# Reordering the eight head units so that a differential-attention unit runs last, with the norm scales, weight buffers and pool sizes adapted to the new order

A Trainium2 kernel in Tile, reviewed for correctness before it was run.

## The reference

~~~python
import math
import jax
import jax.numpy as jnp
from jax import lax
import numpy as np
D_MODEL = 1024
BATCH = 1
SEQ = 2048
DEPTH = 1
DEC_BATCH = 8
DEC_SEQ = 16
PAST_LEN = 512
CHUNK = 64
Q_BLOCK = 128
N_HEADS_A = 4
HEAD_DIM_A = 64
WIDTH_A = N_HEADS_A * 2 * HEAD_DIM_A
N_HEADS_B = 8
HEAD_DIM_B = 64
WIDTH_B = N_HEADS_B * HEAD_DIM_B
IN_WIDTH = 4 * WIDTH_A + 4 * WIDTH_B + 2 * D_MODEL
ROPE_THETA = 10000.0
NORM_EPS = 1e-6
kernel_name = 'streaming_diff_stickbreak_hybrid'
def rms_norm(x, g):
    xf = x.astype(jnp.float32)
    y = xf * lax.rsqrt(jnp.mean(xf * xf, axis=-1, keepdims=True) + NORM_EPS)
    return (y * g.astype(jnp.float32)).astype(x.dtype)
def rope(x, pos):
    half = x.shape[-1] // 2
    inv = ROPE_THETA ** (-jnp.arange(half, dtype=jnp.float32) / half)
    ang = pos.astype(jnp.float32)[:, None] * inv[None, :]
    cos = jnp.cos(ang)[None, :, None, None, :]
    sin = jnp.sin(ang)[None, :, None, None, :]
    xf = x.astype(jnp.float32)
    x1, x2 = xf[..., :half], xf[..., half:]
    return jnp.concatenate([x1 * cos - x2 * sin, x2 * cos + x1 * sin], axis=-1).astype(x.dtype)
def adaln_modulate(x, c, norm_g, w_ada, b_ada):
    mod = c @ w_ada + b_ada
    shift, scale, gate = jnp.split(mod, 3, axis=-1)
    h = rms_norm(x, norm_g) * (1.0 + scale[:, None, :]) + shift[:, None, :]
    return h, gate[:, None, :]
def project_inputs(h, w_in, pos):
    b, s, _ = h.shape
    sizes = [WIDTH_A] * 4 + [WIDTH_B] * 4 + [D_MODEL] * 2
    idx = [int(i) for i in np.cumsum(sizes)[:-1]]
    qa, ka, va, za, qb, kb, vb, zb, ga, gb = jnp.split(h @ w_in, idx, axis=-1)
    qa = rope(qa.reshape(b, s, N_HEADS_A, 2, HEAD_DIM_A), pos)
    ka = rope(ka.reshape(b, s, N_HEADS_A, 2, HEAD_DIM_A), pos)
    va = va.reshape(b, s, N_HEADS_A, 2 * HEAD_DIM_A)
    qb = qb.reshape(b, s, N_HEADS_B, HEAD_DIM_B)
    kb = kb.reshape(b, s, N_HEADS_B, HEAD_DIM_B)
    vb = vb.reshape(b, s, N_HEADS_B, HEAD_DIM_B)
    return qa, ka, va, za, qb, kb, vb, zb, ga, gb
def diff_lambda(lq1, lk1, lq2, lk2, lam_init):
    f32 = jnp.float32
    return (jnp.exp(jnp.sum(lq1.astype(f32) * lk1.astype(f32)))
            - jnp.exp(jnp.sum(lq2.astype(f32) * lk2.astype(f32))) + lam_init)
def diff_attention(q, k, v, qpos, kpos, lam):
    s = jnp.einsum('bqhcd,bkhcd->bhcqk', q, k,
                   preferred_element_type=jnp.float32) * (HEAD_DIM_A ** -0.5)
    mask = (kpos // CHUNK)[None, :] <= (qpos // CHUNK)[:, None]
    p = jax.nn.softmax(jnp.where(mask, s, -jnp.inf), axis=-1)
    w = p[:, :, 0] - lam * p[:, :, 1]
    o = jnp.einsum('bhqk,bkhe->bqhe', w, v, preferred_element_type=jnp.float32)
    return o.astype(v.dtype)
def stick_breaking_attention(q, k, v, qpos, kpos):
    z = jnp.einsum('bqhd,bkhd->bhqk', q, k,
                   preferred_element_type=jnp.float32) * (HEAD_DIM_B ** -0.5)
    mask = kpos[None, :] < qpos[:, None]
    log_1m = jnp.where(mask, jax.nn.log_sigmoid(-z), 0.0)
    log_a = jax.nn.log_sigmoid(z) + lax.cumsum(log_1m, axis=3, reverse=True) - log_1m
    a = jnp.where(mask, jnp.exp(log_a), 0.0)
    o = jnp.einsum('bhqk,bkhd->bqhd', a, v, preferred_element_type=jnp.float32)
    return o.astype(v.dtype)
def merge_branches(oa, ob, za, zb, ga, gb, subln_g, lam_init, w_branch_a, w_branch_b, w_out):
    b, s = oa.shape[:2]
    oa = rms_norm(oa, subln_g) * (1.0 - lam_init)
    ya = (oa.reshape(b, s, WIDTH_A) * jax.nn.silu(za)) @ w_branch_a
    yb = (ob.reshape(b, s, WIDTH_B) * jax.nn.silu(zb)) @ w_branch_b
    return (jax.nn.sigmoid(ga) * ya + jax.nn.sigmoid(gb) * yb) @ w_out
def setup_inputs(seed: int = 0) -> dict:
    key = jax.random.key(seed)
    ks = jax.random.split(key, 24)
    f32 = jnp.float32
    nrm = lambda k, shape, s=1.0: (jax.random.normal(k, shape, f32) * s)
    return {
        'x_prompt': nrm(ks[0], (BATCH, SEQ, D_MODEL)),
        'x_sample': nrm(ks[1], (DEC_BATCH, DEC_SEQ, D_MODEL)),
        'c_prompt': nrm(ks[2], (BATCH, D_MODEL)),
        'c_sample': nrm(ks[3], (DEC_BATCH, D_MODEL)),
        'cache_a_k': nrm(ks[4], (DEPTH, DEC_BATCH, PAST_LEN, N_HEADS_A, 2, HEAD_DIM_A)),
        'cache_a_v': nrm(ks[5], (DEPTH, DEC_BATCH, PAST_LEN, N_HEADS_A, 2 * HEAD_DIM_A)),
        'cache_b_k': nrm(ks[6], (DEPTH, DEC_BATCH, PAST_LEN, N_HEADS_B, HEAD_DIM_B)),
        'cache_b_v': nrm(ks[7], (DEPTH, DEC_BATCH, PAST_LEN, N_HEADS_B, HEAD_DIM_B)),
        'norm_g': 1.0 + nrm(ks[8], (DEPTH, D_MODEL), 0.1),
        'w_ada': nrm(ks[9], (DEPTH, D_MODEL, 3 * D_MODEL), 0.5 * D_MODEL ** -0.5),
        'b_ada': nrm(ks[10], (DEPTH, 3 * D_MODEL), 0.02),
        'w_in': nrm(ks[11], (DEPTH, D_MODEL, IN_WIDTH), D_MODEL ** -0.5),
        'lambda_q1': nrm(ks[12], (DEPTH, HEAD_DIM_A), 0.1),
        'lambda_k1': nrm(ks[13], (DEPTH, HEAD_DIM_A), 0.1),
        'lambda_q2': nrm(ks[14], (DEPTH, HEAD_DIM_A), 0.1),
        'lambda_k2': nrm(ks[15], (DEPTH, HEAD_DIM_A), 0.1),
        'subln_g': 1.0 + nrm(ks[16], (DEPTH, 2 * HEAD_DIM_A), 0.1),
        'w_branch_a': nrm(ks[17], (DEPTH, WIDTH_A, D_MODEL), WIDTH_A ** -0.5),
        'w_branch_b': nrm(ks[18], (DEPTH, WIDTH_B, D_MODEL), WIDTH_B ** -0.5),
        'w_out': nrm(ks[19], (DEPTH, D_MODEL, D_MODEL), D_MODEL ** -0.5),
        'final_g': 1.0 + nrm(ks[20], (D_MODEL,), 0.1),
    }
def reference(x_prompt, x_sample, c_prompt, c_sample, cache_a_k, cache_a_v, cache_b_k, cache_b_v,
              norm_g, w_ada, b_ada, w_in, lambda_q1, lambda_k1, lambda_q2, lambda_k2, subln_g,
              w_branch_a, w_branch_b, w_out, final_g):
    bp, sp, _ = x_prompt.shape
    ns = x_sample.shape[1]
    past = cache_a_k.shape[2]
    pos_p = jnp.arange(sp, dtype=jnp.int32)
    pos_s = past + jnp.arange(ns, dtype=jnp.int32)
    kpos_s = jnp.arange(past + ns, dtype=jnp.int32)
    n_blocks = sp // Q_BLOCK
    xp, xs = x_prompt, x_sample
    pak, pav, pbk, pbv = [], [], [], []
    sak, sav, sbk, sbv = [], [], [], []
    for l in range(DEPTH):
        lam_init = 0.8 - 0.6 * math.exp(-0.3 * l)
        lam = diff_lambda(lambda_q1[l], lambda_k1[l], lambda_q2[l], lambda_k2[l], lam_init)
        h, gate = adaln_modulate(xp, c_prompt, norm_g[l], w_ada[l], b_ada[l])
        qa, ka, va, za, qb, kb, vb, zb, ga, gb = project_inputs(h, w_in[l], pos_p)
        def block(i):
            start = i * Q_BLOCK
            qpos = start + jnp.arange(Q_BLOCK, dtype=jnp.int32)
            oa_blk = diff_attention(lax.dynamic_slice_in_dim(qa, start, Q_BLOCK, axis=1),
                                    ka, va, qpos, pos_p, lam)
            ob_blk = stick_breaking_attention(lax.dynamic_slice_in_dim(qb, start, Q_BLOCK, axis=1),
                                              kb, vb, qpos, pos_p)
            return oa_blk, ob_blk
        oa, ob = lax.map(block, jnp.arange(n_blocks, dtype=jnp.int32))
        oa = jnp.moveaxis(oa, 0, 1).reshape(bp, sp, N_HEADS_A, 2 * HEAD_DIM_A)
        ob = jnp.moveaxis(ob, 0, 1).reshape(bp, sp, N_HEADS_B, HEAD_DIM_B)
        xp = xp + gate * merge_branches(oa, ob, za, zb, ga, gb, subln_g[l], lam_init,
                                        w_branch_a[l], w_branch_b[l], w_out[l])
        pak.append(ka)
        pav.append(va)
        pbk.append(kb)
        pbv.append(vb)
        h, gate = adaln_modulate(xs, c_sample, norm_g[l], w_ada[l], b_ada[l])
        qa, ka, va, za, qb, kb, vb, zb, ga, gb = project_inputs(h, w_in[l], pos_s)
        oa = diff_attention(qa, jnp.concatenate([cache_a_k[l], ka], axis=1),
                            jnp.concatenate([cache_a_v[l], va], axis=1), pos_s, kpos_s, lam)
        ob = stick_breaking_attention(qb, jnp.concatenate([cache_b_k[l], kb], axis=1),
                                      jnp.concatenate([cache_b_v[l], vb], axis=1), pos_s, kpos_s)
        xs = xs + gate * merge_branches(oa, ob, za, zb, ga, gb, subln_g[l], lam_init,
                                        w_branch_a[l], w_branch_b[l], w_out[l])
        sak.append(ka)
        sav.append(va)
        sbk.append(kb)
        sbv.append(vb)
    y_prompt = rms_norm(xp, final_g)
    y_sample = rms_norm(xs, final_g)
    return (y_prompt, y_sample,
            jnp.stack(pak), jnp.stack(pav), jnp.stack(pbk), jnp.stack(pbv),
            jnp.stack(sak), jnp.stack(sav), jnp.stack(sbk), jnp.stack(sbv))
_drawn_inputs = setup_inputs
def setup_inputs(seed=0):
    import zlib
    import numpy as np
    out = dict(_drawn_inputs(seed))
    spreads = {}
    factors = {'lambda_q1': 4.805,
     'lambda_q2': 200.0,
     'lambda_k2': 3.5,
     'subln_g': 3.066,
     'cache_b_k': 2.897}
    for name, (base, spread) in spreads.items():
        noise = np.random.default_rng([zlib.crc32(name.encode()), seed]).standard_normal(out[name].shape)
        drawn = base * np.exp(spread * noise) if base else spread * noise
        out[name] = jnp.asarray(drawn.astype(out[name].dtype))
    for name, factor in factors.items():
        out[name] = (out[name] * factor).astype(out[name].dtype)
    return out
~~~

## The kernel before

This version passed the check below.

Parts that the change does not touch are left out, as marked.

~~~python
import math
from contextlib import ExitStack
import numpy as np
import concourse.bass as bass
import concourse.tile as tile
from concourse import mybir
from concourse._compat import with_exitstack
F32 = mybir.dt.float32
F16 = mybir.dt.float16
BF16 = mybir.dt.bfloat16
I32 = mybir.dt.int32
AF = mybir.ActivationFunctionType
ALU = mybir.AluOpType
AX = mybir.AxisListType
NOSYNC = mybir.DependencyInfo(mybir.DependencyClass.NoSync, mybir.DependencyReason.DATA)
P = 128
D = 1024
KT = D // P
SEQ = 2048
NB = 8
NS = 16
PAST = 512
NT = SEQ // P
GROUPS = [(0, 512), (512, 512), (1024, 512), (1536, 512), (2048, 128)]
EPS = 1e-6
LAM_INIT = 0.8 - 0.6 * math.exp(-0.3 * 0)
NEG = -3.0e38
STICK = 14
SEG = 8
PV_LAG = 2
SC_BUFS = 6
V_LO, V_HI = 0.1, 1.0
W_READY = 10
W_FIRST = 12
WIDE_BUFS = 6
P0_AT = 1.0, 5.0
P0_STEPS = 7.0, 9.0, 10.0, 11.0, 12.0, 12.5, 13.0, 14.0
K_BUFS = 6
V_BUFS = 23
S_TILES = 13
S_PERIOD = 6
H_AT = 2
Q_BUFS = 6
TR_AFTER = 5
LEAD = 5.0
TILE_TIME = 0.6
SAMPLE_TIME = 0.3
GATES = [(u // 2 * 512, u % 2 * 512) for u in range(8)]
C_ROPE = 0
C_ID = C_ROPE + 17 * 96
C_MA = C_ID + 128
C_MB = C_MA + 64
C_MAS = C_MB + 128
C_MBS = C_MAS + 128
C_SEL = C_MBS + 128
C_N = C_SEL + 256
def shape_constants():
    half = 32
    inv = (10000.0 ** (-np.arange(half, dtype=np.float64) / half)).astype(np.float32)
    pos = np.concatenate([np.arange(SEQ), np.tile(PAST + np.arange(NS), NB)]).astype(np.float32)
    ang = (pos[:, None] * inv[None, :]).astype(np.float64)
    cos = np.cos(ang).astype(np.float32).reshape(17, P, half).transpose(1, 0, 2)
# ... lines 63 to 75 left out
def interleave(*streams):
    order = []
    for i, pieces in enumerate(streams):
        lo, hi = 0.0, 1.0
        if isinstance(pieces, tuple):
            pieces, lo, hi = pieces
        total = sum(cost for cost, _ in pieces) or 1.0
        done = 0.0
        for j, (cost, fn) in enumerate(pieces):
# ... lines 85 to 89 left out
def layer_kernel(ctx: ExitStack, tc: tile.TileContext, a: dict):
    nc = tc.nc
    V, S, G, T = nc.vector, nc.scalar, nc.gpsimd, nc.tensor
    load = nc.sync.dma_start
    last_table = [None]
    def act(**kw):
        i = S.activation(**kw)
        if last_table[0] is not None:
            tc.add_manual_dep(i.ins, last_table[0].ins.name, NOSYNC, reason="table order")
# ... lines 99 to 127 left out
    def y_rows(t):
        return y_p[t * P : (t + 1) * P, :] if t < NT else y_s
    def out_rows(name, t, lo, n):
        p, s = outs[name]
        return p[t * P : (t + 1) * P, lo : lo + n] if t < NT else s[:, lo : lo + n]
    dram = ctx.enter_context(tc.tile_pool(name="dram", bufs=1, space=bass.MemoryType.DRAM))
    hT_d = [dram.tile([P, w // P, 2, KT, P], F16, name=f"hT_d{g}") for g, (_, w) in enumerate(GROUPS)]
    o_d = [dram.tile([P, D], F32, name=f"o_d{t}") for t in range(NT + 1)]
    z_d = [dram.tile([P, D], F32, name=f"z_d{t}") for t in range(NT + 1)]
    g_d = [dram.tile([P, 2 * D], F32, name=f"g_d{t}") for t in range(NT + 1)]
    s_d = [dram.tile([P, 384], F32, name=f"s_d{u}") for u in range(8)]
    gate_d = dram.tile([9, D], F32, name="gate_d")
    con = ctx.enter_context(tc.tile_pool(name="con", bufs=1))
    ps = ctx.enter_context(tc.tile_pool(name="ps", bufs=2, space=bass.MemoryType.PSUM))
    tiny = ctx.enter_context(tc.tile_pool(name="tiny", bufs=6))
    unit = ctx.enter_context(tc.tile_pool(name="unit", bufs=2))
    c01 = ctx.enter_context(ExitStack())
    def buffers_of_4k(name, n):
        pool = ctx.enter_context(tc.tile_pool(name=name, bufs=1, side="right", reuse_waits="tile"))
        return [pool.tile([P, 1024], F32, name=f"{name}{i}") for i in range(n)]
    free = buffers_of_4k("wa", 8)
    hs = buffers_of_4k("hs", 3)
    kvp = c01.enter_context(tc.tile_pool(name="kvp", bufs=2))
    stg = c01.enter_context(tc.tile_pool(name="stg", bufs=2))
    BANKS = {"mm": 2, "s": 3, "t": 1, "o": 2}
    def bank(tag, dt=F32):
        return ps.tile([P, 512 if dt == F32 else 1024], dt, tag=tag, name=f"ps_{tag}", bufs=BANKS[tag])
    ident = con.tile([P, P], F32, name="ident")
    S.dma_start(out=ident, in_=a["shapes"][:, C_ID : C_ID + P])
    id16 = con.tile([P, P], F16, name="id16")
    V.tensor_copy(out=id16, in_=ident)
    idb = con.tile([P, P], BF16, name="idb")
    V.tensor_copy(out=idb, in_=ident)
    masks = con.tile([P, C_SEL - C_MA], BF16, name="masks")
# ... lines 162 to 165 left out
    ones = con.tile([P, P], F32, name="ones")
    V.memset(ones, 1.0)
    zero_t = con.tile([P, 1], F32, name="zero_t")
# ... lines 169 to 173 left out
    def scales(square, pool, name, n=1):
        tag = "sc" if n == 1 else f"sc{n}"
        kw = {} if n == 1 else dict(bufs=1)
        q = tiny.tile([P, n], F32, tag=tag + "_q", name="sc_q", **kw)
        V.tensor_scalar(out=q, in0=square, scalar1=2.0 ** -46, scalar2=None, op0=ALU.max)
        f = tiny.tile([P, n], I32, tag=tag + "_f", name="sc_f", **kw)
        V.tensor_scalar(out=f, in0=q.bitcast(I32), scalar1=24, scalar2=None, op0=ALU.logical_shift_right)
        e = tiny.tile([P, 2 * n], I32, tag=tag + "_e", name="sc_e", **kw)
        V.tensor_scalar(out=e[:, 0:n], in0=f, scalar1=-1.0, scalar2=204.0, op0=ALU.mult, op1=ALU.add)
        V.tensor_scalar(out=e[:, n : 2 * n], in0=f, scalar1=50.0, scalar2=None, op0=ALU.add)
        s = pool.tile([P, 2 * n], I32, tag=name, name=name)
        V.tensor_scalar(out=s, in0=e, scalar1=23, scalar2=None, op0=ALU.logical_shift_left)
        return s.bitcast(F32)
    def rsqrt(sums, n, width, pool, name):
        m, tag = (4, "rs") if n <= 4 else (n, f"rs{n}")
        kw = {} if n <= 4 else dict(bufs=1)
        q = tiny.tile([P, m], F32, tag=tag + "_q", name="rs_q", **kw)[:, 0:n]
        V.tensor_scalar(out=q, in0=sums, scalar1=1.0 / width, scalar2=EPS, op0=ALU.mult, op1=ALU.add)
        i = tiny.tile([P, m], I32, tag=tag + "_i", name="rs_i", **kw)[:, 0:n]
        V.tensor_scalar(out=i, in0=q.bitcast(I32), scalar1=1, scalar2=None, op0=ALU.logical_shift_right)
        y = pool.tile([P, m], I32, tag=name, name=name)[:, 0:n]
        V.tensor_scalar(out=y, in0=i, scalar1=-1.0, scalar2=1597463007.0, op0=ALU.mult, op1=ALU.add)
        y = y.bitcast(F32)
        t, w = (tiny.tile([P, m], F32, tag=tag + x, name="rs" + x, **kw)[:, 0:n] for x in ("_t", "_w"))
# ... lines 198 to 206 left out
    def rsqrt_one(sums, width, pool, name):
        c = tiny.tile([P, 4], F32, tag="r1", name="r1")
# ... lines 209 to 212 left out
        y = pool.tile([P, 1], I32, tag=name, name=name)
# ... lines 214 to 223 left out
    def sum_squares(src, n, dst, width=1024, scale=1.0):
        for i in range(0, n, width):
            junk = tiny.tile([P, width], F16, tag="junk", name="junk", bufs=1)
# ... lines 227 to 229 left out
    def add_up(acc, n):
        if n == 1:
            return acc[:, 0:1]
        col = tiny.tile([P, 1], F32, tag="col", name="col")
# ... lines 234 to 238 left out
        elif on is G:
            G.tensor_scalar(out=hi, in0=src, scalar1=s, scalar2=0.0, op0=ALU.mult, op1=ALU.add)
        else:
            V.tensor_scalar(out=hi, in0=src, scalar1=s, scalar2=None, op0=ALU.mult)
        V.scalar_tensor_tensor(out=lo, in0=src, scalar=s, in1=hi, op0=ALU.mult, op1=ALU.subtract)
    lam = con.tile([P, 1], F32, name="lam")
    ls_i = con.tile([P, 2], I32, name="ls_i")
    ls = ls_i.bitcast(F32)
    nlam = con.tile([P, 1], F32, name="nlam")
    g8 = con.tile([P, 1], F32, name="g8")
    nh2 = con.tile([P, 1], F32, name="nh2")
    sh_box = []
    units = [None] * 8
    def prepare_unit(u):
        h, kind = u // 2, u % 2
        U = dict(h=h, kind=kind, u=u, w=[], wg=[], bufs=[])
        units[u] = U
        raw = {}
        g0, gw = GATES[u]
        gk = 1024 // gw if gw else 0
        def fetch(name, k):
            raw[name, k] = b = free.pop(0)
            if name == "w":
                st = b.rearrange("p (k j n) -> p k j n", k=2, n=P)
                for i in range(2):
                    load(out=st[:, i, :, :], in_=w_in[:, k + i, :].rearrange("p (j n) -> p j n", n=512)[:, 4 * kind : 4 * kind + 4, h * P : (h + 1) * P])
            else:
                load(out=b.rearrange("p (k n) -> p k n", k=gk), in_=w_in[:, k : k + gk, 4096 + g0 : 4096 + g0 + gw])
        def norm(name, k, i):
            if k == 0:
                U[name + "acc"] = unit.tile([P, 4], F32, tag=name + "acc", name=name + "acc")
            fetch(name, k)
            sum_squares(raw[name, k], 1024, U[name + "acc"][:, i : i + 1])
        def bounds():
            fsq = total(add_up(U["wacc"], 4))
            U["sw"] = scales(fsq, unit, "sw")
            U["fsq"] = unit.tile([P, 1], F32, tag="fsq", name="fsq")
            V.tensor_copy(out=U["fsq"], in_=fsq)
        def bounds_g():
            U["sg"] = scales(total(add_up(U["gacc"], KT // gk)), unit, "sg")
        def split_to(name, k):
            b = free.pop(0)
            U["bufs"].append(b)
            free.append(raw[name, k])
            return raw[name, k], b.bitcast(F16)
        def cut(k):
# ... lines 285 to 289 left out
        def gate_cut(k):
            st, w = split_to("g", k)
            w = w.rearrange("p (k f n) -> p k f n", k=gk, f=2)
            split(w[:, :, 0, :], w[:, :, 1, :], st.rearrange("p (k n) -> p k n", k=gk), U["sg"][:, 0:1], S if k else G)
            U["wg"].append(w)
        pieces = [lambda k=k: norm("w", k, k // 2) for k in range(0, KT, 2)] + [bounds] + [lambda k=k: cut(k) for k in range(0, KT, 2)]
# ... lines 296 to 298 left out
    def finish_unit(u):
        U = units[u]
        sw, sh = U["sw"], sh_box[0]
        sc = con.tile([P, 7], F32, name=f"usc{u}")
        V.tensor_tensor(out=sc[:, 0:1], in0=U["fsq"], in1=nh2, op=ALU.mult)
        sq = scales(sc[:, 0:1], con, f"sq{u}")
        V.tensor_tensor(out=sc[:, 1:2], in0=sw[:, 1:2], in1=sh[:, 1:2], op=ALU.mult)
        V.tensor_tensor(out=sc[:, 2:3], in0=sc[:, 1:2], in1=sq[:, 0:1], op=ALU.mult)
# ... lines 307 to 310 left out
        else:
            V.tensor_scalar(out=sc[:, 5:6], in0=sq[:, 1:2], scalar1=2.0 ** -STICK, scalar2=None, op0=ALU.mult)
        if "sg" in U:
            V.tensor_tensor(out=sc[:, 6:7], in0=U["sg"][:, 1:2], in1=sh[:, 1:2], op=ALU.mult)
        U["sc"], U["sq"], U["k"], U["v"] = sc, sq, {}, {}
    wsums = con.tile([P, 16], F32, name="wsums")
    osums = con.tile([P, NT + 1, 4], F32, name="osums")
    qs = c01.enter_context(tc.tile_pool(name="qs", bufs=1))
    turns, wts = [0], [(c01.enter_context(tc.tile_pool(name="wta", bufs=1)), 3)]
    qbuf = [qs.tile([P, 2, 2, 2, 64], F16, name=f"qbuf{i}") for i in range(2)]
# ... lines 321 to 327 left out
    def project(U, t):
# ... lines 329 to 331 left out
        def start():
            if t in at_hand:
                box["h"] = at_hand.pop(t)
            else:
                if (U["u"], t) not in ahead:
                    fetch_h(U["u"], t)
                box["h"] = ahead.pop((U["u"], t))
            box["p"] = bank("mm")
            if kind == 0:
                box["r"] = stg.tile([P, 96], F32, tag="rope", name="rope")
# ... lines 342 to 353 left out
        def finish():
            p, s2, s = box["p"], sc[:, 2:3], sq[:, 0:1]
            pr = stg.tile([P, 512], F32, tag="pr", name="pr", bufs=3)
            first = P * kind if t < NT else 0
            S.activation(out=pr[:, first:512], in_=p[:, first:512], func=AF.Identity, scale=sc[:, 1:2])
            if t < NT:
                qb = qbuf[t % len(qbuf)]
                k16 = stg.tile([P, 2, 2, 64], F16, tag="k16", name="k16")
                vt = kvp.tile([P, 2, 2, 64], F16, tag="v", name="v", bufs=V_BUFS)
# ... lines 363 to 369 left out
            if kind == 0:
                cosT, sinT = box["r"][:, 0:32], box["r"][:, 32:96]
                x4 = pr[:, 0:256].rearrange("p (c f d) -> p c f d", c=4, f=2)
                rot = stg.tile([P, 256], F32, tag="rot", name="rot")
                r2 = stg.tile([P, 256], F32, tag="r2", name="r2", bufs=1)
# ... lines 375 to 380 left out
                if t < NT:
                    halves(vt, p[:, 256:384], s2)
                    query(rot[:, 0:128], s)
                    halves(k16, rot[:, 128:256], s)
            else:
                rot = pr
            if kind == 1 and t < NT:
                halves(vt, p[:, 256:384], s2)
                halves(k16, p[:, 128:256], s2)
                query(p[:, 0:128], s2)
            nk, nv = ("ak", "av") if kind == 0 else ("bk", "bv")
            load(out=out_rows(nk, t, h * P, P), in_=rot[:, 128:256])
# ... lines 393 to 398 left out
            else:
                U["v"][t] = vt
                U["q16", t], U["k16", t] = qb, k16
        g0, gw = GATES[U["u"]]
        per = 1024 // gw if gw else 0
        def gate_piece(n):
# ... lines 405 to 415 left out
    def transpose_qk(U, t):
# ... lines 417 to 425 left out
        if i == 0:
            U["k"][g] = kvp.tile([P, 2, 512], F16, tag="k", name="k", bufs=K_BUFS)
        U["q", t] = qst = stg.tile([P, 4, P], F16, tag="qst", name="qst", bufs=Q_BUFS)
# ... lines 429 to 435 left out
    def buffers(job, seg):
        if "p" not in seg:
            for x in "pn":
                if early_sc:
                    seg[x] = early_sc[job["t"] % 2 * 2 + "pn".index(x)]
                elif job["t"] == NT:
                    seg[x] = job["pool"].tile([P, 5 * P], F32, tag="dsc", name="dsc", bufs=4)
                else:
                    seg[x] = scp.tile([P, SEG * P + 4], F32, tag=x, name="sc_" + x, bufs=SC_BUFS)
    def evacuate(job, seg, c, p, lo, n, sc_pos, sc_neg, ch):
        buffers(job, seg)
        if job["U"]["kind"] == 0:
            if "mx" not in job:
                job["mx"] = tiny.tile([P, 2, 4], F32, tag="mx", name="mx")
# ... lines 450 to 457 left out
    def turn(job, seg, scale=None):
# ... lines 459 to 471 left out
        seg["wt"] = pool.tile([P, 2 * SEG, P], F16, tag="wt", name="wt", bufs=bufs)
        nc.sync.dma_start_transpose(out=seg["wt"][:, 0 : 2 * nb, :], in_=w16[:, 0 : 2 * nk])
    def softmax_pair(job):
        segs = job["segs"]
        nm = tiny.tile([P, 2], F32, tag="nm", name="nm")
        V.tensor_reduce(out=nm, in_=job["mx"][:, :, 0 : job["nch"]], axis=AX.X, op=ALU.max, negate=True)
        l = tiny.tile([P, 2, 2], F32, tag="l", name="l")
# ... lines 479 to 483 left out
        r = tiny.tile([P, 3], F32, tag="r", name="r")
# ... lines 485 to 498 left out
    def stick(seg, later, lo, n, src):
        nk = (seg["hi"] - seg["lo"]) * P
        dst = seg["n"]
        if lo + n == nk and later is None:
            first = 2.0 ** STICK
        else:
# ... lines 505 to 509 left out
    def stick_pair(job):
# ... lines 511 to 521 left out
        seg["wt"] = pool.tile([P, 2 * SEG, P], F16, tag="wt", name="wt", bufs=bufs)
# ... lines 523 to 528 left out
    def scores(U, t, jobs):
        sc, kind = U["sc"], U["kind"]
        nch = t // 4 + 1
        pair = kind == 1 and t < SEG // 2
        own = [new_job(U, t, c, t + 1) for c in range(1 if pair else 1 + kind)]
        jobs += own
        def chunk(c, ch):
# ... lines 536 to 541 left out
            T.matmul(p[:, 0:n], qst[:, c, :], kk[:, c, 0:n], start=True, stop=False)
            T.matmul(p[:, 0:n], qst[:, 2 + c, :], kk[:, c, 0:n], start=False, stop=not diag)
            if diag:
                m = mask_a if kind == 0 else mask_b
# ... lines 546 to 554 left out
            if kind == 0:
                if diag and c == 1:
                    softmax_pair(job)
                return
# ... lines 559 to 561 left out
            if ch * 4 == seg["lo"]:
                if later is not None:
                    stick_weights(job, later, None)
                if i == 0:
# ... lines 566 to 569 left out
    def natural(U, t, po, pool=stg):
        kind = U["kind"]
        o = pool.tile([P, P], F32, tag="o", name="o")
# ... lines 573 to 576 left out
        ob = pool.tile([P, P], F32, tag="ob", name="ob", bufs=1)
# ... lines 578 to 582 left out
    def store(U, t, o):
        ui = (U["h"] + 4 * U["kind"]) * P
        if U["kind"] == 0:
            sum_squares(o, P, osums[:, t, U["h"] : U["h"] + 1])
        load(out=o_d[t][:, ui : ui + P], in_=o)
    def pv_block(job, seg, po, wj, vt, first, last):
# ... lines 589 to 596 left out
    def pv_pair(job):
        U, t, seg = job["U"], job["t"], job["segs"][0]
        nb = seg["hi"]
        def block(c, j):
            if c == 0 and j == 0:
                U["po", t] = bank("o")
            po, wt, vt = U["po", t], seg["wt"], U["v"][j]
            T.matmul(po[:, c * P : (c + 1) * P], wt[:, 2 * nb * c + j, :], vt[:, c, :, :], start=(j == 0), stop=False)
            T.matmul(po[:, c * P : c * P + 64], wt[:, 2 * nb * c + nb + j, :], vt[:, c, 0, :], start=False, stop=(j == nb - 1))
            if c == 1 and j == nb - 1:
                store(U, t, natural(U, t, U.pop(("po", t))))
        return [(1.5, lambda c=c, j=j: block(c, j)) for c in range(2) for j in range(nb)]
    def pv(job):
        U, t, c = job["U"], job["t"], job["c"]
        if U["kind"] == 1 and t < SEG // 2:
            return pv_pair(job)
        segs = job["segs"] if U["kind"] == 0 else job["segs"][::-1]
        order = [(seg, j) for seg in segs for j in range(seg["hi"] - seg["lo"])]
        def block(i):
            seg, j = order[i]
            if i == 0 and (U["kind"] == 0 or c == 0):
                U["po", t] = bank("o")
            pv_block(job, seg, U["po", t], j, U["v"][seg["lo"] + j], i == 0, i == len(order) - 1)
            if i == len(order) - 1 and (U["kind"] == 0 or c == 1):
                store(U, t, natural(U, t, U.pop(("po", t))))
        return [(1.5, lambda i=i: block(i)) for i in range(len(order))]
    def sample(U, dec, fixed):
# ... lines 624 to 628 left out
        def fetch():
            box["s"] = sam = dec.tile([P, 384], F32, tag="dsam", name="dsam", bufs=2)
            load(out=sam, in_=s_d[U["u"]])
        def cache(name, i):
            tag, bufs = ("dk", 2) if name == nk else ("dv", 4)
            box[name, i] = kc = dec.tile([P, 8, P], F32, tag=tag, name=tag, bufs=bufs)
# ... lines 635 to 646 left out
        def keys(i, half):
            if half == 0:
                box["k", i] = dec.tile([P, 8, P], F32, tag="dks", name="dks", bufs=4)
# ... lines 650 to 653 left out
        def scores_all():
            box["jobs"] = [new_job(U, NT, c, 5, dec) for c in range(heads)]
            mask = mask_as if kind == 0 else mask_bs
            pn = bank("s")
# ... lines 658 to 688 left out
            pt = bank("t")
            T.transpose(pt[:, 0:P], w[:, 512:640], ident)
            S.copy(out=wn[:, c, :], in_=pt[:, 0:P])
        def values():
            po = bank("s")
            n = 128 // heads
            for c in range(heads):
                cols = slice(c * n, c * n + n)
                T.matmul(po[:, cols], wn[:, c, :], box["s"][:, 256 + c * n : 256 + c * n + n], start=True, stop=False)
                for r in range(2):
                    for j in range(4):
                        for i in range(4):
                            T.matmul(po[i * 32 : i * 32 + 32, cols], wz[c][:, j, 2 * i + r, :], box[nv, i][:, r * 4 + j, cols],
                                     start=False, stop=(r == 1 and j == 3))
            o = dec.tile([P, P], F32, tag="o", name="o", bufs=2)
            S.activation(out=o, in_=po[:, 0:P], func=AF.Identity, scale=box["jobs"][0]["r"] if kind == 0 else 2.0 ** -STICK)
            store(U, NT, o)
        def one(fn, *args):
            return (1.0, lambda: fn(*args))
        loads = [(nk, 0), (nk, 1), (nk, 2), (nk, 3), (nv, 0), (nv, 1), (nv, 2), (nv, 3)]
        steps = [[] for _ in range(13)]
        steps[0] += [one(fetch)]
        for i, x in enumerate(loads):
            steps[i] += [one(cache, *x)]
        for i in range(4):
            steps[2 + i] += [one(keys, i, 0), one(keys, i, 1)]
        steps[5] += [one(queries)]
        steps[7] += [one(scores_all)]
        for c in range(heads):
# ... lines 718 to 720 left out
    def norms():
        srcs = [w[:, k, :] for w in (w_ba, w_bb) for k in range(4)] + [w_out[:, k, :] for k in range(KT)]
        srcs = [(src, wsums[:, i : i + 1], g8 if i < 4 else 1.0) for i, src in enumerate(srcs)]
        def one(src, dst, scale):
            st = free.pop(0)
            free.append(st)
            load(out=st, in_=src)
            sum_squares(st, 1024, dst, scale=scale)
# ... lines 729 to 734 left out
    def begin(u, t):
        if t == NT:
            if u > 0:
                free.extend(units[u - 1]["bufs"])
            finish_unit(u)
    def projection(m):
        u, t = steps[m]
        made = []
        def piece(i):
            if i == 0:
                begin(u, t)
                made.extend(project(units[u], t))
            if i == H_AT and not at_hand and m + 1 < len(steps) and steps[m + 1] not in ahead:
                fetch_h(*steps[m + 1])
            made[i]()
        return [lambda i=i: piece(i) for i in range(12 + 3 * GATES[u][1] // 128)]
    starts = []
    for m in range(len(steps)):
        starts.append(len(line))
        for i, fn in enumerate(projection(m)):
            line.append((m, fn))
            if i == TR_AFTER and m > 0 and steps[m - 1][1] < NT:
                line.append((m - 1, lambda m=m: transpose_qk(units[steps[m - 1][0]], steps[m - 1][1])))
    line.append((len(steps) - 1, lambda: transpose_qk(units[7], NT - 1)))
# ... lines 759 to 761 left out
        m = min(int(x), len(steps) - 1)
        return starts[m] + (starts[m + 1] - starts[m]) * (x - m)
    def take(target, need):
        i = at[0]
        out = []
        while i < len(line) and (i < target or any(m <= need for m, _ in line[i : i + 14])):
            out.append((1.0, line[i][1]))
            i += 1
        at[0] = i
        return out
    def duration(t):
        return SAMPLE_TIME if t == NT else TILE_TIME + (t + 1) / 4
    def ripe(k, n):
        t = steps[k][1]
        if n >= len(steps) or n <= len(P0_STEPS) or 3 < t < NT and not (t == NT - 1 and steps[k][0] % 2 == 0):
            return True
        return sum(duration(t) for _, t in steps[k + 1 : n]) >= (1.0 if t == NT - 1 else 1.5)
    def attention(n):
        made, qk, vs = [], [], []
        if n < len(steps) and steps[n][1] < NT:
            qk = scores(units[steps[n][0]], steps[n][1], made)
        while len(done) <= n - PV_LAG and ripe(len(done), n):
            for job in jobs[len(done)]:
                vs += pv(job)
            done.append(n)
        jobs.append(made)
        return qk, (vs, V_LO, V_HI)
    ab = con.tile([P, 2, KT, 9], F32, name="ab")
    with tc.tile_pool(name="p0", bufs=1) as p0:
        def wide_tile():
            return p0.tile([P, KT, 256], F32, tag="wide", name="wide", bufs=WIDE_BUFS)
        def hp_tile(dt):
            return p0.tile([P, 4096], F32, tag="hp", name="hp", bufs=2).bitcast(dt)
# ... lines 795 to 806 left out
        bg = p0.tile([32, P], F32, name="bg")
# ... lines 808 to 815 left out
        cT = p0.tile([P, KT, 32], F32, name="cT")
        V.memset(cT, 0.0)
        V.tensor_copy(out=cT[:, :, 0:9], in_=pt[:, 0 : KT * 16].rearrange("p (k r) -> p k r", r=16)[:, :, 0:9])
        bgT = p0.tile([P, 32], F32, name="bgT")
        V.tensor_copy(out=bgT, in_=pt[:, 128:160])
        mod = p0.tile([P, 24, 9], F32, name="mod")
        def modulation(n):
# ... lines 823 to 828 left out
            ms = p0.tile([P, 512], F32, tag="tmp", name="tmp", bufs=3)
# ... lines 830 to 851 left out
        le = p0.tile([P, 2], F32, name="le")
# ... lines 853 to 856 left out
        lb = p0.tile([P, 1], F32, name="lb")
# ... lines 858 to 860 left out
        lf = p0.tile([P, 1], I32, name="lf")
        V.tensor_scalar(out=lf, in0=lb.bitcast(I32), scalar1=23, scalar2=None, op0=ALU.logical_shift_right)
        lx = p0.tile([P, 2], I32, name="lx")
# ... lines 864 to 869 left out
        b1 = p0.tile([P, 8], F32, name="b1")
# ... lines 871 to 873 left out
        mcol = p0.tile([P, 2], F32, name="mcol")
        jb = p0.tile([P, KT * 9], F32, name="jb")
# ... lines 876 to 883 left out
        first = p0.tile([P, 5], F32, name="first")
# ... lines 885 to 892 left out
        mx1 = p0.tile([1, 1], F32, name="mx1")
# ... lines 894 to 898 left out
        V.tensor_copy(out=nh2, in_=pm3[:, 0:1])
        sh_box.append(scales(nh2, con, "sh"))
        sh = sh_box[0]
        V.tensor_scalar(out=ab.rearrange("p a k r -> p (a k r)"), in0=ab.rearrange("p a k r -> p (a k r)"),
                        scalar1=sh[:, 0:1], scalar2=None, op0=ALU.mult)
        nb = p0.tile([P, KT], F32, name="nb")
        V.tensor_scalar(out=nb, in0=ab[:, 1, :, 0], scalar1=-1.0, scalar2=None, op0=ALU.mult)
        ss[0] = rsqrt(first, 5, D, p0, "rstd5")
        ss[4] = ss[0][:, 4:5]
        def normed(g):
            t0, w = GROUPS[g]
            nt = w // P
            def square(i):
                if i == 0:
                    ss[g] = p0.tile([P, 4], F32, tag="ss", name="ss", bufs=2)
                sum_squares(xs[g][i], D, ss[g][:, i : i + 1])
                if i == nt - 1:
                    ss[g] = rsqrt(ss[g], nt, D, p0, "rstd")
            def scale(i):
                x = xs[g][i]
                r = ss[g][:, i : i + 1]
                if g == 0 and i % 2:
                    V.tensor_scalar(out=x, in0=x, scalar1=r, scalar2=None, op0=ALU.mult)
                else:
                    G.tensor_scalar(out=x, in0=x, scalar1=r, scalar2=0.0, op0=ALU.mult, op1=ALU.add)
            if g not in xs:
                xs[g] = load_x(t0 // P, nt)
            squared = [] if g in ss else [(0.5, lambda i=i: square(i)) for i in range(nt)]
            return squared + [(1.0, lambda i=i: scale(i)) for i in range(nt)]
        def modulated(g):
# ... lines 929 to 931 left out
            def piece(k):
                if k == 0:
                    tile_of = hp_tile(F16) if nt > 1 else p0.tile([P, 1024], F32, name="hp_s").bitcast(F16)
# ... lines 935 to 940 left out
                tmp = p0.tile([P, 512], F32, tag="tmp", name="tmp", bufs=3)
# ... lines 942 to 958 left out
        def gates():
            def last():
                gateT = p0.tile([P, KT, 9], F32, name="gateT")
# ... lines 962 to 978 left out
        for g in range(2):
            interleave(modulated(g), normed(g + 1), take(position(P0_AT[g]), -1))
        early_sc.extend(free)
        del free[:]
        attention(0)
        for t, to in enumerate(P0_STEPS):
            work, beside = [], []
            if t in (0, 2):
# ... lines 987 to 989 left out
            elif t < 6:
                beside = gates()[t - 4 : t - 3]
            interleave(work, beside, take(position(to), t + 2), *attention(t + 1))
            if t == 4:
                for m in range(3):
                    at_hand.pop(NT - 3 + m)
                    fetch_h(*steps[NT - 2 + m])
        at_hand.clear()
    free += early_sc
    del early_sc[:]
    scp = c01.enter_context(tc.tile_pool(name="scp", bufs=1, reuse_waits="tile"))
    wtb = (c01.enter_context(tc.tile_pool(name="wtb", bufs=1, reuse_waits="tile")), 2)
    wts[:] = [wts[0], wtb, wts[0], wtb, wts[0]]
    (gts,) = buffers_of_4k("gt", 1)
    free += buffers_of_4k("wb", 8)
    whole = sum(duration(t) for _, t in steps)
    first_step = len(P0_STEPS) + 1
    past = sum(duration(t) for _, t in steps[:first_step])
    start = len(steps) * past / whole
    back += prepare_unit(1)
    cuts = None
    branch_weights = list(range(8))
    def portion(pieces, t, end):
        rest = sum(duration(i) for i in range(t % NT, end)) + (SAMPLE_TIME if t == NT else 0)
        return pieces if t % NT >= end - 1 else int(pieces * duration(t) / rest + 0.5)
    L = {}
    def cut(dst, st, src, k, j, s, n):
        dst, st = dst.rearrange("p (f k n) -> p f k n", f=2, k=2), st.rearrange("p (k n) -> p k n", k=2)
        load(out=st, in_=src[:, k : k + 2, j * 512 : (j + 1) * 512])
        split(dst[:, 0, :, :], dst[:, 1, :, :], st, s, S if n % 2 else G)
        return dst
    def inputs(t):
        o, z = hs[0:2]
        load(out=o, in_=o_d[t])
        load(out=z, in_=z_d[t])
        gs = []
        for j in range(2):
            gs.append(L["g"][(2 * len(begun) + j) % 4].rearrange("p (b n) -> p b n", b=2))
            load(out=gs[j], in_=g_d[t].rearrange("p (b n) -> p b n", b=2)[:, :, j * 512 : (j + 1) * 512])
        begun.append(t)
        r = L["orms"][:, 4 * t : 4 * t + 4] if t < NT else rsqrt(osums[:, NT, :], 4, P, tiny, "rA")
        for n in range(2):
            c = slice(n * 512, (n + 1) * 512)
            sg = bank("mm")
            act(out=sg, in_=z[:, c], func=AF.Sigmoid)
            G.tensor_tensor(out=o[:, c], in0=o[:, c], in1=z[:, c], op=ALU.mult)
            if n == 1:
                V.tensor_tensor(out=o[:, c], in0=o[:, c], in1=sg, op=ALU.mult)
            else:
                for h in range(4):
                    c = slice(h * P, (h + 1) * P)
                    V.scalar_tensor_tensor(out=o[:, c], in0=sg[:, c], scalar=r[:, h : h + 1], in1=o[:, c], op0=ALU.mult, op1=ALU.mult)
        for g in gs:
            act(out=g, in_=g, func=AF.Sigmoid)
        acc = tiny.tile([P, 1], F32, tag="uacc", name="uacc")
# ... lines 1045 to 1048 left out
        iu = unit.tile([P, 1], F32, tag="iu", name="iu")
# ... lines 1050 to 1054 left out
    def branches(st):
        def half(j, br):
# ... lines 1057 to 1060 left out
            for wi, ui in ((0, 0), (0, 1), (1, 0)):
                for k in range(4):
                    T.matmul(pb, st["u"][:, ui * 8 + br * 4 + k, :], L["wb"][br * 4 + k // 2 * 2 + j][:, wi, k % 2, :], start=(n == 0), stop=(n == 11))
                    n += 1
            V.scalar_tensor_tensor(out=g, in0=pb, scalar=st["iu"], in1=g, op0=ALU.mult, op1=ALU.mult)
# ... lines 1066 to 1069 left out
        def finish():
            acc = tiny.tile([P, 2], F32, tag="yacc", name="yacc")
# ... lines 1072 to 1078 left out
            iy = unit.tile([P, 1], F32, tag="iy", name="iy")
# ... lines 1080 to 1082 left out
    def turned_y(st):
        st["y"] = yT = L["y"].bitcast(F16).rearrange("p (k n) -> p k n", n=P)
        nc.sync.dma_start_transpose(out=yT, in_=st["y16"].rearrange("p f n -> p (f n)"))
    tiles = list(range(NT - 1)) + [NT, NT - 1]
    states, begun = {}, []
    def branch_weight():
        i = branch_weights.pop(0)
        if i == 0:
            L["s"] = [scales(total(add_up(wsums[:, lo : lo + 8], 8)), con, f"s_w{lo}") for lo in (0, 8)]
            L["sa"] = con.tile([P, 1], F32, name="sa")
            V.tensor_tensor(out=L["sa"], in0=L["s"][0][:, 0:1], in1=g8, op=ALU.mult)
            L["wb"] = []
        br, k, j = i // 4, i // 2 % 2 * 2, i % 2
        st, dst = free.pop(0), free.pop(0)
        L["wb"].append(cut(dst.bitcast(F16), st, (w_ba, w_bb)[br], k, j, (L["sa"], L["s"][0][:, 0:1])[br], i // 2))
        free.append(st)
    def early_work():
        free.extend(units[7]["bufs"])
        def first(t):
            if "orms" not in L:
                L["orms"] = rsqrt(osums[:, 0:NT, :].rearrange("p t h -> p (t h)"), 4 * NT, P, con, "orms")
            states[t] = inputs(t)
            if t == tiles[0]:
                turned(states[t])
        def early(i):
            if i == 0:
                L["first"] = [fn for _, fn in branches(states[tiles[0]])] + [lambda: turned_y(states[tiles[0]])]
            L["first"][i]()
        def rest():
            L["g"], L["u"], (L["y"], L["y16"]) = free[0:4], free[4:6], free[6:8]
        return [branch_weight for _ in branch_weights] + [rest] + [lambda t=t: first(t) for t in tiles[0:2]] \
            + [lambda i=i: early(i) for i in range(5)]
    for n in range(first_step, len(steps) + PV_LAG):
        if n < len(steps):
            u, t = steps[n]
            past += duration(t)
            if t == NT and u < 7:
                back += prepare_unit(u + 1)
            if u == 7 and not back and not spare and len(branch_weights) > 1:
                branch_weight()
            if back:
# ... lines 1124 to 1130 left out
        if n < NT + 1:
            target = position(P0_STEPS[-1] + (NT + 1 + LEAD - P0_STEPS[-1]) * (pace - start) / (NT + 1 - start))
        else:
            target = position(pace + LEAD)
        pieces = take(target, min(n + 1, len(steps) - 1))
        if at[0] == len(line) and not pieces and not spare:
            if cuts is None:
                cuts = early_work()
# ... lines 1139 to 1142 left out
    with ExitStack() as c2:
        def pool2(name, bufs):
            return c2.enter_context(tc.tile_pool(name=name, bufs=bufs, reuse_waits="tile"))
        dec = pool2("dec", 1)
        res = pool2("res", 1)
        s2 = pool2("s2", 2)
        wb, (s_b, s_o) = L["wb"], L["s"]
        wo = []
        for j in range(2):
            for k in range(0, KT, 2):
                st = s2.tile([P, D], F32, tag="x", name="x", bufs=2)
                wo.append(cut(res.tile([P, 2048], F16, name=f"wo{len(wo)}"), st, w_out, k, j, s_o[:, 0:1], k // 2))
        gate = res.tile([P, D], F32, name="gate")
        sel = res.tile([16, 256], F32, name="sel")
        load(out=sel, in_=a["shapes"][0:16, C_SEL : C_SEL + 256])
        fg = gts
        def gate_rows(i, n):
            pg = bank("t")
            gsm = s2.tile([P, 512], F32, tag="sg", name="gsm", bufs=2)
            load(out=gsm[0:9, :], in_=gate_d[:, n * 512 : (n + 1) * 512])
            T.matmul(pg, sel[0:9, i * P : (i + 1) * P], gsm[0:9, :], start=True, stop=True)
            return pg
        def output(t, st):
            box = {}
            def half(j):
                if j == 0:
                    box["x"] = s2.tile([P, D], F32, tag="x", name="x2", bufs=2)
                    load(out=box["x"], in_=x_rows(t))
                x = box["x"]
                c = slice(j * 512, (j + 1) * 512)
                po = bank("o")
                n = 0
                for yi, wi in ((0, 0), (0, 1), (1, 0)):
                    for k in range(KT):
                        T.matmul(po, st["y"][:, yi * 8 + k, :], wo[j * 4 + k // 2][:, wi, k % 2, :], start=(n == 0), stop=(n == 3 * KT - 1))
                        n += 1
                m = s2.tile([P, 512], F32, tag="sg", name="m", bufs=2)
                if t < NT:
                    V.scalar_tensor_tensor(out=m, in0=po, scalar=st["iy"], in1=gate[:, c], op0=ALU.mult, op1=ALU.mult)
                else:
                    S.activation(out=m, in_=po, func=AF.Identity, scale=st["iy"])
                    V.tensor_tensor(out=m, in0=m, in1=gate_rows(1, j), op=ALU.mult)
                G.tensor_tensor(out=x[:, c], in0=m, in1=x[:, c], op=ALU.add)
                if j == 1:
                    acc = tiny.tile([P, 1], F32, tag="facc", name="facc")
                    sum_squares(x, D, acc)
                    r = rsqrt_one(acc, D, tiny, "rF")
                    V.scalar_tensor_tensor(out=x, in0=x, scalar=r, in1=fg, op0=ALU.mult, op1=ALU.mult)
                    load(out=y_rows(t), in_=x)
            return [(5.2, lambda j=j: half(j)) for j in range(2)]
        fixed = [res.tile([P, NB, 32], F32, name="qz"), res.tile([P, 2, P], F32, name="qn"), res.tile([P, P], F32, name="kn"),
                 [res.tile([P, 4, NB, 32], F32, name=f"wz{c}") for c in range(2)], res.tile([P, 2, P], F32, name="wn")]
# ... lines 1195 to 1197 left out
        for u in range(8):
            for i, pieces in enumerate(sample(units[u], dec, fixed)):
                if S_PERIOD * u + i == len(lane):
                    lane.append([])
# ... lines 1202 to 1210 left out
        for n in range(NT + 2):
            work = []
            if 0 < n <= NT:
                work += branches(states[tiles[n]])
            if n + 1 <= NT:
                work.insert(2, (0.9, lambda n=n: turned(states[tiles[n + 1]])))
            if n + 2 <= NT:
                work.insert(5, (0.1, lambda n=n: states.update({tiles[n + 2]: inputs(tiles[n + 2])})))
            if n > 0:
                work += output(tiles[n - 1], states.pop(tiles[n - 1]))
            if 0 < n <= NT:
                work.append((0.9, lambda n=n: turned_y(states[tiles[n]])))
            interleave(work, aside(n))
_INS = ['x_prompt', 'x_sample', 'c_prompt', 'c_sample', 'cache_a_k', 'cache_a_v', 'cache_b_k', 'cache_b_v',
        'norm_g', 'w_ada', 'b_ada', 'w_in', 'lambda_q1', 'lambda_k1', 'lambda_q2', 'lambda_k2', 'subln_g',
        'w_branch_a', 'w_branch_b', 'w_out', 'final_g']
_OUTS = [(1, 2048, 1024), (8, 16, 1024),
         (1, 1, 2048, 4, 2, 64), (1, 1, 2048, 4, 128), (1, 1, 2048, 8, 64), (1, 1, 2048, 8, 64),
         (1, 8, 16, 4, 2, 64), (1, 8, 16, 4, 128), (1, 8, 16, 8, 64), (1, 8, 16, 8, 64)]
def kernel(**inputs):
# ... lines 1231 to 1234 left out
    for name in _INS + ["shapes"]:
        v = shape_constants() if name == "shapes" else np.ascontiguousarray(inputs[name])
        arrays[f"in_{name}_dram"] = v
        aps[name] = nc.dram_tensor(f"in_{name}_dram", v.shape, mybir.dt.from_np(v.dtype), kind="ExternalInput").ap()
    for i, shape in enumerate(_OUTS):
        aps[f"out_{i}"] = nc.dram_tensor(f"out_{i}_dram", shape, F32, kind="ExternalOutput").ap()
# ... lines 1241 to 1245 left out
~~~

## The change

An `ORDER` table replaces the strict alternation of the two attention kinds, so that the last unit is a differential-attention head with no gate weights. The per-head norm scales of the first two output tiles are now computed tile by tile, because the full `osums` table is complete only after that last unit. Two stick-breaking units now follow each other, so one more 4 KiB weight buffer is added. The space for it comes from fewer `tiny` slots, a single sample `o` slot, a single `m` slot, and gate rows staged in the `dks` slots.

~~~diff
--- before.py
+++ after.py
@@ -44,9 +44,10 @@
 TR_AFTER = 5
 LEAD = 5.0
 TILE_TIME = 0.6
 SAMPLE_TIME = 0.3
-GATES = [(u // 2 * 512, u % 2 * 512) for u in range(8)]
+ORDER = [(0, 0), (0, 1), (1, 0), (1, 1), (2, 1), (2, 0), (3, 1), (3, 0)]
+GATES = [(h * 512, kind * 512) for h, kind in ORDER]
 C_ROPE = 0
 C_ID = C_ROPE + 17 * 96
 C_MA = C_ID + 128
 C_MB = C_MA + 64
@@ -138,9 +139,9 @@
     s_d = [dram.tile([P, 384], F32, name=f"s_d{u}") for u in range(8)]
     gate_d = dram.tile([9, D], F32, name="gate_d")
     con = ctx.enter_context(tc.tile_pool(name="con", bufs=1))
     ps = ctx.enter_context(tc.tile_pool(name="ps", bufs=2, space=bass.MemoryType.PSUM))
-    tiny = ctx.enter_context(tc.tile_pool(name="tiny", bufs=6))
+    tiny = ctx.enter_context(tc.tile_pool(name="tiny", bufs=5))
     unit = ctx.enter_context(tc.tile_pool(name="unit", bufs=2))
     c01 = ctx.enter_context(ExitStack())
     def buffers_of_4k(name, n):
         pool = ctx.enter_context(tc.tile_pool(name=name, bufs=1, side="right", reuse_waits="tile"))
@@ -249,9 +250,9 @@
     nh2 = con.tile([P, 1], F32, name="nh2")
     sh_box = []
     units = [None] * 8
     def prepare_unit(u):
-        h, kind = u // 2, u % 2
+        h, kind = ORDER[u]
         U = dict(h=h, kind=kind, u=u, w=[], wg=[], bufs=[])
         units[u] = U
         raw = {}
         g0, gw = GATES[u]
@@ -699,9 +700,9 @@
                     for j in range(4):
                         for i in range(4):
                             T.matmul(po[i * 32 : i * 32 + 32, cols], wz[c][:, j, 2 * i + r, :], box[nv, i][:, r * 4 + j, cols],
                                      start=False, stop=(r == 1 and j == 3))
-            o = dec.tile([P, P], F32, tag="o", name="o", bufs=2)
+            o = dec.tile([P, P], F32, tag="o", name="o", bufs=1)
             S.activation(out=o, in_=po[:, 0:P], func=AF.Identity, scale=box["jobs"][0]["r"] if kind == 0 else 2.0 ** -STICK)
             store(U, NT, o)
         def one(fn, *args):
             return (1.0, lambda: fn(*args))
@@ -772,9 +773,9 @@
     def duration(t):
         return SAMPLE_TIME if t == NT else TILE_TIME + (t + 1) / 4
     def ripe(k, n):
         t = steps[k][1]
-        if n >= len(steps) or n <= len(P0_STEPS) or 3 < t < NT and not (t == NT - 1 and steps[k][0] % 2 == 0):
+        if n >= len(steps) or n <= len(P0_STEPS) or 3 < t < NT and not (t == NT - 1 and ORDER[steps[k][0]][1] == 0):
             return True
         return sum(duration(t) for _, t in steps[k + 1 : n]) >= (1.0 if t == NT - 1 else 1.5)
     def attention(n):
         made, qk, vs = [], [], []
@@ -1000,9 +1001,9 @@
     scp = c01.enter_context(tc.tile_pool(name="scp", bufs=1, reuse_waits="tile"))
     wtb = (c01.enter_context(tc.tile_pool(name="wtb", bufs=1, reuse_waits="tile")), 2)
     wts[:] = [wts[0], wtb, wts[0], wtb, wts[0]]
     (gts,) = buffers_of_4k("gt", 1)
-    free += buffers_of_4k("wb", 8)
+    free += buffers_of_4k("wb", 9)
     whole = sum(duration(t) for _, t in steps)
     first_step = len(P0_STEPS) + 1
     past = sum(duration(t) for _, t in steps[:first_step])
     start = len(steps) * past / whole
@@ -1026,9 +1027,14 @@
         for j in range(2):
             gs.append(L["g"][(2 * len(begun) + j) % 4].rearrange("p (b n) -> p b n", b=2))
             load(out=gs[j], in_=g_d[t].rearrange("p (b n) -> p b n", b=2)[:, :, j * 512 : (j + 1) * 512])
         begun.append(t)
-        r = L["orms"][:, 4 * t : 4 * t + 4] if t < NT else rsqrt(osums[:, NT, :], 4, P, tiny, "rA")
+        if t in tiles[0:2] or t == NT:
+            r = rsqrt(osums[:, t, :], 4, P, tiny, "rA")
+        else:
+            if "orms" not in L:
+                L["orms"] = rsqrt(osums[:, 0:NT, :].rearrange("p t h -> p (t h)"), 4 * NT, P, con, "orms")
+            r = L["orms"][:, 4 * t : 4 * t + 4]
         for n in range(2):
             c = slice(n * 512, (n + 1) * 512)
             sg = bank("mm")
             act(out=sg, in_=z[:, c], func=AF.Sigmoid)
@@ -1098,10 +1104,8 @@
         free.append(st)
     def early_work():
         free.extend(units[7]["bufs"])
         def first(t):
-            if "orms" not in L:
-                L["orms"] = rsqrt(osums[:, 0:NT, :].rearrange("p t h -> p (t h)"), 4 * NT, P, con, "orms")
             states[t] = inputs(t)
             if t == tiles[0]:
                 turned(states[t])
         def early(i):
@@ -1157,9 +1161,9 @@
         load(out=sel, in_=a["shapes"][0:16, C_SEL : C_SEL + 256])
         fg = gts
         def gate_rows(i, n):
             pg = bank("t")
-            gsm = s2.tile([P, 512], F32, tag="sg", name="gsm", bufs=2)
+            gsm = dec.tile([P, 8, P], F32, tag="dks", name="dks", bufs=4).rearrange("p j n -> p (j n)")[:, 0:512]
             load(out=gsm[0:9, :], in_=gate_d[:, n * 512 : (n + 1) * 512])
             T.matmul(pg, sel[0:9, i * P : (i + 1) * P], gsm[0:9, :], start=True, stop=True)
             return pg
         def output(t, st):
@@ -1175,9 +1179,9 @@
                 for yi, wi in ((0, 0), (0, 1), (1, 0)):
                     for k in range(KT):
                         T.matmul(po, st["y"][:, yi * 8 + k, :], wo[j * 4 + k // 2][:, wi, k % 2, :], start=(n == 0), stop=(n == 3 * KT - 1))
                         n += 1
-                m = s2.tile([P, 512], F32, tag="sg", name="m", bufs=2)
+                m = s2.tile([P, 512], F32, tag="sg", name="m", bufs=1)
                 if t < NT:
                     V.scalar_tensor_tensor(out=m, in0=po, scalar=st["iy"], in1=gate[:, c], op0=ALU.mult, op1=ALU.mult)
                 else:
                     S.activation(out=m, in_=po, func=AF.Identity, scale=st["iy"])
~~~

## The check

The check is the build for the chip, then a run in the instruction-level simulator with its race detector on. The run must end, and the outputs must be finite and agree with the reference within bounds. The ways it can end:

A. it passes
B. a data race: two accesses to the same memory (SBUF, PSUM or DRAM) that nothing orders, a PSUM bank conflict among them
C. a semaphore race: a wait that different increments can meet, or an increment or clear that is not ordered with a wait and can change what the wait sees
D. deadlock or hang: instructions wait on each other for ever, whether the build finds the cycle, the simulator stops, or the run times out
E. NaN or inf turns up in an output or on the way
F. wrong values: finite, but they differ from the reference by more than the check allows
G. a read of memory that was never written or still holds another tile's data, or an access out of bounds
H. the build refuses the kernel: no space, an operand or instruction that the hardware rules do not allow, or a check of the builder such as low-precision accumulation
I. the chip stops the program with an error

## The review, before the run

**Unit mapping.** `ORDER` holds each (head, kind) pair once. `GATES` gives width 512 to kind 1 only, at offsets 0, 512, 1024 and 1536, so all 2048 gate columns are still written. Visible code outside the edit takes the kind from `U["kind"]`. `ripe`, which used unit parity, now reads `ORDER`.

**Weight buffers.** A kind-0 unit keeps 4 buffers and a kind-1 unit keeps 8. Preparing a kind-1 unit peaks at 9: four finished cuts, four raw gate buffers, and the one popped in `split_to`. The kinds run 0,1,0,1,1,0,1,0, so the worst moment is unit 3 holding 8 while unit 4 prepares: 8 + 9 = 17. The stock is 8 + 9 = 17. Between pieces one buffer stays free, enough for the pop and append in `norms`. Unit 2's buffers return in `begin(3, NT)`, which precedes attention step (3, NT). At the end, unit 7 holds 4 and seven branch weights hold 7, leaving 6. After `early_work` and the last weight, 9 are free, and `rest` takes 8.

**`osums`.** Column 3 is now written in unit 7.
- Tiles 0 and 1 read `osums[:, t, :]` in `early_work`, which starts only once `line` is exhausted, near tile 13 of unit 7. `ripe` releases the PV of tiles 0 and 1 at about tiles 3 and 4, so their `store` comes first. The `o_d[t]` load already needed this order.
- Tile 2 builds `orms` in the c2 loop, after the main loop's `PV_LAG` tail has emitted every PV.
- `inputs(NT)` needs all sample stores, which its `o_d[NT]` load already required.
- The formula is unchanged, so values agree.

**`tiny` at 5.** The longest-lived visible tag is `r`, held for the sample tile from softmax until `values`. `rA` is allocated three times over the whole kernel. The other visible tags are short-lived scratch.

**`wt`, `k`, `v` at the new kind-1 to kind-1 border.** For t < 4 a kind-1 step uses one paired job, so it takes one `wt` as kind 0 does. Tile 15 of kind 1 is released after two steps, not three. Five `wt`, six `k` and 23 `v` slots face no larger demand.

**`m` with one slot.** Leaving `gsm` in the same tag would have made `gate_rows` wait for the `m` that waits for it. `gsm` now sits in `dks`, so `m` only waits for the previous GpSimd add.

**`gsm` in `dks`.** Shape and `bufs=4` match the sample use, and only the written `[0:9, 0:512]` part is read. `gate_rows(1, j)` runs after all samples. The `gate_rows(0, ...)` calls are not shown. Before the sample lane they are harmless. In the middle of a unit's four `keys` they could wait for a slot held until `scores_all`, while `pg` occupies the only "t" bank in tag order.

**Sample `o` with one slot.** Its readers are `sum_squares` and the DMA, and neither depends on the next unit.

**Sample scratch.** Two adjacent kind-1 units need four `dsc` tiles each. The second set starts at lane 13 relative to the first unit, whose 13 steps end at lane 12.

**Space.** The Trainium skill's SBUF page leaves about 208 KiB (212992 B) per partition. Visible tiles come to about 212.1 kB with the attention pools and 212.0 kB in c2, so under 1 kB remains for tiles in omitted lines. The trims (about 640 B from `tiny`, 512 B, 2048 B) look fitted to that limit.

The least trusted places are this space margin and the hidden `gate_rows(0, ...)` call. No visible line breaks either.

A 79%, B 2%, C 1%, D 7%, E 1%, F 2%, G 2%, H 5%, I 1%.

Forecast: A.

## The result

The version passed the check. It also gave the right result on a Trainium2 chip.

## An earlier try

An earlier version of this change deadlocked:

~~~text
DeadlockException: Deadlock detected!
Tile gsm_26069 (needed by I-26070, InstDMACopy from kernel.py::1166) is waiting for a slot of tag 'sg' of pool 's2' (bufs=1); all of that tag's slots are held by m_26066.
Tile ps_o_26155 (needed by I-26156, InstMatmult from kernel.py::1181) is waiting for a slot of tag 'o' of pool 'ps' (bufs=2); all of that tag's slots are held by ps_o_26074, ps_o_26127.
If the tiles on a line above must be live at the same time, raise bufs= for their tag or give some of them another tag.
  line 1245, in kernel: with tile.TileContext(nc, schedule_with_timeline_sim=True) as tc:
~~~

From that version to this one:

~~~diff
--- before.py
+++ after.py
@@ -1156,19 +1156,19 @@
             for k in range(0, KT, 2):
                 st = s2.tile([P, D], F32, tag="x", name="x", bufs=2)
                 wo.append(cut(res.tile([P, 2048], F16, name=f"wo{len(wo)}"), st, w_out, k, j, s_o[:, 0:1], k // 2))
         gate = res.tile([P, D], F32, name="gate")
         sel = res.tile([16, 256], F32, name="sel")
         load(out=sel, in_=a["shapes"][0:16, C_SEL : C_SEL + 256])
         fg = gts
         def gate_rows(i, n):
             pg = bank("t")
-            gsm = s2.tile([P, 512], F32, tag="sg", name="gsm", bufs=1)
+            gsm = dec.tile([P, 8, P], F32, tag="dks", name="dks", bufs=4).rearrange("p j n -> p (j n)")[:, 0:512]
             load(out=gsm[0:9, :], in_=gate_d[:, n * 512 : (n + 1) * 512])
             T.matmul(pg, sel[0:9, i * P : (i + 1) * P], gsm[0:9, :], start=True, stop=True)
             return pg
         def output(t, st):
             box = {}
             def half(j):
                 if j == 0:
                     box["x"] = s2.tile([P, D], F32, tag="x", name="x2", bufs=2)
                     load(out=box["x"], in_=x_rows(t))
~~~

## Which parts matter

Each of these was run through the same check:

- the change without its part at lines 142 to 253 (from `tiny = ctx.enter_context(tc.tile_pool(name="tiny", bufs=6))`) of the kernel before: passed the check
- the change without its part at lines 703 to 776 (from `o = dec.tile([P, P], F32, tag="o", name="o", bufs=2)`) of the kernel before: passed the check
- the change without its part at lines 1161 to 1179 (from `gsm = s2.tile([P, 512], F32, tag="sg", name="gsm", bufs=2)`) of the kernel before: was refused by the build ("ValueError: Not enough space for pool "s2" with 12 kb per partition, max_allocated=0 in MemoryType.SB. There was 11 kb per partition left /   Pool allocated at kernel.py:1149 /   line 1246, in kernel: layer_kernel(tc, aps)")

## Why

**The `sg` and `dks` tags decide.** In `half(j)` for the sample tile, code order is:
1. `S.activation(out=m, ...)`, the first write of `m`, which takes a slot.
2. Inside `gate_rows(1, j)`, the load into `gsm`.
3. The matmul into `pg`.
4. `V.tensor_tensor(out=m, in0=m, in1=gate_rows(1, j), op=ALU.mult)`.
5. The GpSimd add, the last reader of `m`.

In the earlier try `m` and `gsm` shared tag `sg` with one slot. The later tile, `gsm`, waited for the slot of the earlier one, `m`. That slot is freed only after steps 4 and 5, which need `pg` and so need `gsm`. The message names exactly this pair: `gsm_26069` waits, `m_26066` holds. Its second line, about `ps_o_26155`, fits as a consequence: each `po` is read by the instruction that writes an `m`, and a later `m` needs the same slot.

The passing version puts `gsm` in `dks`. There `gate_rows(1, j)` waits for tiles that come earlier in code, the samples' key tiles and earlier `gsm` tiles, whose readers are also earlier. A later `m` waits for an earlier `G.tensor_tensor`. Neither wait points forward. The calls `gate_rows(0, ...)` are in lines left out; the passing run shows that they close no cycle either.

**Space.** Keeping two `sg` slots did not fit beside the rest of the change. Pool `s2` holds two `x` tiles of 4 KiB and the `sg` tiles of 2 KiB: 12 KiB with two, 10 KiB with one. The run without this part was refused, with 12 kb wanted and 11 kb left. The move to `dks` costs no space, since those four slots already exist at 4 KiB each.

The two smaller trims are not needed one at a time. The run with `tiny` back at 6 passed, and so did the run with the sample `o` back at two slots; the first also put back the old unit order in `prepare_unit`, the second the old test in `ripe`, neither of which changes a tile's size. Both restored together is not run.

**Weight buffers.** While unit 3 (kind 1, 8 buffers) is live, unit 4 (also kind 1) prepares and peaks at 9. That is 17, the stock after `buffers_of_4k("wb", 9)`. With 8 there would be 16, and `b = free.pop(0)` in `split_to` would meet an empty list. This is a count from the code, with lines 296 to 298 left out; it is not run. At the end, nine buffers are free and `rest` takes eight.

**`osums`.** Head 3 of kind 0 is now unit 7, so its column is filled last. `early_work` reads only `osums[:, t, :]` for `tiles[0:2]`, whose `store` precedes it in code. `orms` is first built for tile 2 by `inputs(tiles[n + 2])` at n = 0 of the last loop. Had the full `rsqrt` stayed in `first`, it would have read cells that unit 7 had not yet stored, which hold NaN in the simulator unless a line left out fills `osums`. That is not run. The values agree because the same elementwise formula is applied to four columns instead of 64.

**Order and `ripe`.** The run without lines 142 to 253 also restored `h, kind = u // 2, u % 2` while `GATES` kept the new order, and it passed. So gate columns and unit kind need not move together. The run without lines 703 to 776 restored the parity test in `ripe` and passed, so reading the kind from `ORDER` there is not needed for this check. No run drops the test altogether.

**Not settled.** No run isolates the ninth `wb` buffer or the `osums` change. How the sample lane is spread in `aside` is in lines left out.

## On a chip

The version also gave the right result on a Trainium2 chip, so the question is closed for that run. The matmul groups printed in full open with `start=True`, and the change alters no matmul flag.

## The review in hindsight

The forecast was right, and the step that decided it was this: "Leaving `gsm` in the same tag would have made `gate_rows` wait for the `m` that waits for it." The earlier try deadlocked on exactly that pair. The review then followed the replacement slot through `dks` and kept a doubt there for the `gate_rows(0, ...)` calls it could not see.

The counts of 17 weight buffers and the order of the `osums` reads against the stores were worked out from code and agree with the pass, though no run isolates them.

One loose sentence stands in the space paragraph: "The trims (about 640 B from `tiny`, 512 B, 2048 B) look fitted to that limit." It does not say whether each trim is needed. The runs show that leaving out the 2048 B from `sg` alone is refused, while leaving out either small trim alone passes. That agrees with the margin of under 1 kB that the review had counted. Whether both small trims can be undone together is not run, so the sentence is not refuted.

## What to carry to other kernels

When a tag's slot count is cut, list every tile of that tag in code order and ask whether the holder's last reader depends on a later tile of the same tag; if it does, one slot deadlocks. Moving the later tile to an existing tag whose slots are at least as large and whose holders are all finished by earlier code removes that cycle without new space; check the waits in the new tag in the same way. When work is reordered to run last, check every table that was read whole before that work and narrow the early reads to the cells already written. When several trims pay for one new buffer, do not assume that each is needed: leave them out one at a time.
